# A change to a kernel

A Trainium2 kernel in raw Bass. Each change is traced through the code before it is run; then its result is given, and at the end why.

## The inputs

From the reference program:

~~~python
D_MODEL = 2048
BATCH = 1
SEQ = 256
DEPTH = 1
CHUNK = 64
EPS = 1e-6
SSM_EXPAND = 2
D_INNER = SSM_EXPAND * D_MODEL
SSM_HEAD_DIM = 64
SSM_HEADS = D_INNER // SSM_HEAD_DIM
SSM_GROUPS = 8
SSM_HPG = SSM_HEADS // SSM_GROUPS
SSM_STATE = 128
SSM_CONV = 4
CONV_DIM = D_INNER + 2 * SSM_GROUPS * SSM_STATE
ATTN_HEAD_DIM = 128
ATTN_Q_HEADS = 16
ATTN_KV_HEADS = 4
ATTN_QPK = ATTN_Q_HEADS // ATTN_KV_HEADS
ATTN_SCALE = ATTN_HEAD_DIM ** -0.5
IDX_HEADS = 16
IDX_HEAD_DIM = 64
IDX_SCALE = (IDX_HEAD_DIM ** -0.5) * (IDX_HEADS ** -0.5)
TOPK_MAX = 256
Q_BLOCK = 128
N_BRANCHES = 2
D_FF = 2 * D_MODEL
FFN_CONV = 3
IN_SPLITS = (D_INNER, CONV_DIM, SSM_HEADS,
             ATTN_Q_HEADS * ATTN_HEAD_DIM, ATTN_KV_HEADS * ATTN_HEAD_DIM, ATTN_KV_HEADS * ATTN_HEAD_DIM,
             IDX_HEADS * IDX_HEAD_DIM, IDX_HEAD_DIM, IDX_HEADS,
             N_BRANCHES * D_MODEL)
D_IN_PROJ = sum(IN_SPLITS)
kernel_name = "hybrid_ssd_dsa_gated_sandwich"
def setup_inputs(seed: int = 0) -> dict:
    key = jax.random.key(seed)
    ks = jax.random.split(key, 24)
    f32 = jnp.float32
    nrm = lambda k, shape, fan_in: jax.random.normal(k, shape, f32) * (fan_in ** -0.5)
    gain = lambda k: 1.0 + 0.02 * jax.random.normal(k, (DEPTH, D_MODEL), f32)
    dt0 = jnp.exp(jax.random.uniform(ks[9], (DEPTH, SSM_HEADS), f32) * (math.log(0.1) - math.log(0.001)) + math.log(0.001))
    dt_bias = dt0 + jnp.log(-jnp.expm1(-dt0))
    a_log = jnp.log(jax.random.uniform(ks[10], (DEPTH, SSM_HEADS), f32, 1.0, 16.0))
    return {
        "x": jax.random.normal(ks[0], (BATCH, SEQ, D_MODEL), f32),
        "norm_mix_pre": gain(ks[1]),
        "norm_mix_post": gain(ks[2]),
        "norm_ffn_pre": gain(ks[3]),
        "norm_ffn_post": gain(ks[4]),
        "w_in": nrm(ks[5], (DEPTH, D_MODEL, D_IN_PROJ), D_MODEL),
        "b_gate": 0.01 * jax.random.normal(ks[6], (DEPTH, N_BRANCHES * D_MODEL), f32),
        "conv_xbc_w": nrm(ks[7], (DEPTH, SSM_CONV, CONV_DIM), SSM_CONV),
        "conv_xbc_b": 0.01 * jax.random.normal(ks[8], (DEPTH, CONV_DIM), f32),
        "dt_bias": dt_bias,
        "a_log": a_log,
        "d_skip": 1.0 + 0.02 * jax.random.normal(ks[11], (DEPTH, SSM_HEADS), f32),
        "ssm_norm": 1.0 + 0.02 * jax.random.normal(ks[12], (DEPTH, D_INNER), f32),
        "w_ssm_out": nrm(ks[13], (DEPTH, D_INNER, D_MODEL), D_INNER),
        "w_attn_out": nrm(ks[14], (DEPTH, ATTN_Q_HEADS * ATTN_HEAD_DIM, D_MODEL), ATTN_Q_HEADS * ATTN_HEAD_DIM),
        "w_mix_out": nrm(ks[15], (DEPTH, D_MODEL, D_MODEL), D_MODEL),
        "w_up": nrm(ks[16], (DEPTH, D_MODEL, 2 * D_FF), D_MODEL),
        "conv_ffn_w": nrm(ks[17], (DEPTH, FFN_CONV, 2 * D_FF), FFN_CONV),
        "conv_ffn_b": 0.01 * jax.random.normal(ks[18], (DEPTH, 2 * D_FF), f32),
        "w_down": nrm(ks[19], (DEPTH, D_FF, D_MODEL), D_FF),
    }
def setup_inputs(seed=0):
    import zlib
    import numpy as np
    out = dict(_drawn_inputs(seed))
    spreads = {}
    factors = {'norm_mix_post': 3.354,
     'norm_ffn_pre': 3.55,
     'norm_ffn_post': 4.975,
     'b_gate': 8.0,
     'conv_xbc_b': 5.074,
     'd_skip': 5.215,
     'ssm_norm': 3.513,
     'conv_ffn_b': 7.095}
    for name, (base, spread) in spreads.items():
        noise = np.random.default_rng([zlib.crc32(name.encode()), seed]).standard_normal(out[name].shape)
        drawn = base * np.exp(spread * noise) if base else spread * noise
        out[name] = __import__('jax').numpy.asarray(drawn.astype(out[name].dtype))
    for name, factor in factors.items():
        out[name] = (out[name] * factor).astype(out[name].dtype)
    return out
~~~

## The kernel

This version passes the check below. Parts that the changes do not touch are left out, as marked.

~~~python
from contextlib import ExitStack
import concourse.bass as bass
from concourse import mybir
F32 = mybir.dt.float32
F32R = mybir.dt.float32r
BF16 = mybir.dt.bfloat16
ALU = mybir.AluOpType
ACT = mybir.ActivationFunctionType
AXIS = mybir.AxisListType
P = 128
T = 256
D = 2048
KT = D // P
D_INNER, D_FF = 4096, 4096
GROUPS, HPG, HEAD, STATE = 8, 8, 64, 128
HEADS = GROUPS * HPG
GX = D_INNER // GROUPS // P
QH, KVH = 16, 4
IDXH = 16
TOPK = 64
EPS = 1e-6
ATTN_SCALE = float(P) ** -0.5
IDX_SCALE = (64.0 ** -0.5) * (16.0 ** -0.5)
NONE = -1e30
TAKEN = -3e38
# ... lines 26 to 36 left out
PAR = {}
_at = 0
for _name, _n in (("mix_pre", 16), ("ffn_pre", 16), ("gate_b", 32), ("xbc_b", 48), ("ssm_norm", 32),
                  ("ffn_b", 64), ("xbc_w", 192), ("ffn_w", 192)):
    PAR[_name] = _at
    _at += _n
PAR_ROWS = _at
PAR["skip"] = 5 * P
PAR_COLS = 5 * P + 32
HALF, TILE = {}, {}
_h = _t = 0
for _name, _halves, _tiles in (("Q", 136, 34), ("S", 320, 80), ("G", 128, 32), ("O", 192, 32), ("M", 64, 8),
                               ("U", 256, 64), ("D", 128, 8)):
    HALF[_name], TILE[_name] = _h, _t
    _h += _halves
    _t += _tiles
HALVES = _h
LEAD = 3
LOADS, EXTRA_LOADS = 2, 2
MISC_Q = 3 + IDXH
MISC_S = 9
MISC_G = MISC_Q + GROUPS * MISC_S
PAR_LOADS = 12
X_CHUNK = 512
H_TURNS = [()] + [(2 * j + 4, 2 * j + 5) for j in range(1, 6)] + [(), ()]
WIDE = 512
H2_TURNS = [range(6)] + [(2 * j + 4, 2 * j + 5) for j in range(1, 6)] + [(), ()]
class Links:
    def __init__(self, eng, sem):
        self.eng, self.sem, self.n, self.shift, self.per = eng, sem, 0, 0, 0
    def link(self, ins):
        ins.then_inc(self.sem, 1)
        self.n += 1
        return self.n
    def linked(self, mark=None):
        self.eng.wait_ge(self.sem, (self.n if mark is None else mark) + self.shift)
    def enter(self, i, first, per):
        self.start, self.per, self.shift = self.n, per, (i - first) * per
    def leave(self, turns):
        assert self.n - self.start == self.per, (self.n - self.start, self.per)
        self.n, self.shift = self.start + self.per * turns, 0
def build(nc, x, norm_mix_pre, norm_mix_post, norm_ffn_pre, norm_ffn_post, w_in, b_gate, conv_xbc_w,
          conv_xbc_b, dt_bias, a_log, d_skip, ssm_norm, w_ssm_out, w_attn_out, w_mix_out, w_up,
          conv_ffn_w, conv_ffn_b, w_down, out):
    ctx = ExitStack()
    with ctx:
        def sem(name):
            return ctx.enter_context(nc.semaphore(name))
        ARENA = 207 * 1024 + 512
        base = (nc.sbuf_base + 63) // 64 * 64
        ctx.enter_context(nc.sbuf_tensor("arena", [P, ARENA // 4], F32))
        K = 1024
        def place(name, shape, dt, at):
            size = 2 if dt == BF16 else 4
            for s in shape[1:]:
                size *= s
            at = (at + 31) // 32 * 32
            assert at + size <= ARENA, name
            return nc.alloc_sbuf_tensor_at(name, shape, dt, offset=base + at), at + size
        RH, RY, RO, RG = 0, 32 * K, 96 * K, 128 * K
        RR = 160 * K
# ... lines 98 to 176 left out
        bank = [ctx.enter_context(nc.psum_tensor(f"bank{b}", [P, 512], F32)) for b in range(8)]
# ... lines 178 to 180 left out
        main_out, tile_out = sem("main_out"), sem("tile_out")
        misc_ready, misc_read = sem("misc_ready"), sem("misc_read")
        x_in = [sem("x_in0"), sem("x_in1")]
        mix_in, mix_mm, mix_out = sem("mix_in"), sem("mix_mm"), sem("mix_out")
# ... lines 185 to 193 left out
        staged_attn, staged_ssd = sem("staged_attn"), sem("staged_ssd")
# ... lines 195 to 208 left out
        def col(name, n):
            at = PAR[name] + n
            return par[:, at:at + 1] if isinstance(at, int) else par[:, bass.ds(at, 1)]
        def tile_of(tensor, n):
            if isinstance(n, int):
                return tensor[:, n, :]
            return tensor[:, bass.ds(n, 1), :].rearrange("p a t -> p (a t)")
        def rows_of(a):
            return a.rearrange("a (t p) -> (a t) p" if len(a.shape) == 2 else "a k (t p) -> (a k t) p", p=P)
# ... lines 218 to 232 left out
            def slot_free(u):
                sp.wait_ge(lo_done, 2 * u - 6)
            def plain(w, m, c, u, s):
                if not isinstance(u, int) or u >= 4:
                    slot_free(u)
                for k in (1, 0):
                    sp.dma_start(raw[:, s, 2 * k:2 * k + 2, :],
                                 w[:, 4 * m + 2 * k:4 * m + 2 * k + 2, bass.ds(c, 256)]).then_inc(raw_in[s], 16)
            def two(w, m, g, u, s):
                slot_free(u)
                for k in range(2):
                    src = w[:, 4 * m:4 * m + 4, k, bass.ds(g, 1), :].rearrange("p t g c -> p t (g c)")
                    sp.dma_start(raw[:, s, :, P * k:P * k + P], src).then_inc(raw_in[s], 16)
            def wide(w, m, c, u, s):
                slot_free(u)
                for k in range(2):
                    sp.dma_start(raw[:, s, 2 * k:2 * k + 2, :].rearrange("p a c -> p (a c)"),
                                 w[:, 2 * m + k:2 * m + k + 1, bass.ds(c, WIDE)].rearrange("p a c -> p (a c)")).then_inc(
                                     raw_in[s], 16)
# ... lines 252 to 302 left out
        def _(pool):
# ... lines 304 to 334 left out
            cs_dram = nc.dram_tensor("cs_dram", (HEADS, T), F32, kind="Internal").ap()
# ... lines 336 to 338 left out
            def spread_rows(i, q):
                src = cs_dram[bass.ds(i * HPG + 4 * q, 4), :].partition_broadcast(P)
                pool.dma_start(cs_rows[:, 4 * q:4 * q + 4, 0:T], src).then_inc(rows_in[q], 16)
                pool.dma_start(cs_rows[:, 4 * q:4 * q + 4, T:3 * P], src[:, :, P:T]).then_inc(rows_in[q], 16)
            def stage_attention(i):
                for a in range(2):
                    pool.tensor_copy(q_st[:, a, :], tile_of(q_t, i * 2 + a))
                pool.tensor_copy(k_st[:], tile_of(k_t, i // 2))
                pool.tensor_copy(v_st[:], tile_of(v_tok, i // 2)).then_inc(staged_attn, 1)
            def stage_ssd(i):
                for s in range(2):
                    at = (lambda a: a[:, s, i * HPG:i * HPG + HPG]) if isinstance(i, int) else (
                        lambda a: a[:, s, bass.ds(i * HPG, HPG)])
                    pool.tensor_copy(dt_st[:, s, :], at(dw_tok))
                    last = pool.tensor_copy(ncs_st[:, s, :], at(ncs_tok))
                last.then_inc(staged_ssd, 1)
            for q in range(2):
                spread_rows(0, q)
            pool.wait_ge(tile_out, 20)
            stage_attention(0)
            stage_ssd(0)
            with pool.Fori(1, GROUPS) as i:
                pool.wait_ge(misc_ready, i * MISC_S + (MISC_Q - MISC_S + 7))
                stage_attention(i)
                for q in range(2):
                    pool.wait_ge(dec_done, i * HPG + (4 * q + 4 - HPG))
                    spread_rows(i, q)
                stage_ssd(i)
            with pool.Fori(0, GROUPS) as i:
                for n in range(3):
                    pool.wait_ge(sq_done, i * 4 + (n + 2))
                    if n:
                        pool.wait_ge(sq_added, i * 3 + n)
                    pool.tensor_tensor(sq_sum[:], sq[:, 0, :] if n == 0 else sq_sum[:], sq[:, (n + 1) % 2, :],
                                       ALU.add).then_inc(sq_added, 1)
            pool.wait_ge(half_used, HALF["M"])
            for s in range(2):
                pool.dma_start(x_again[:, s, :], x_view[:, s, :]).then_inc(x_again_in, 16)
            pool.dma_start(mix_gain[:], norm_mix_post.rearrange("a d -> (a d)").partition_broadcast(P)).then_inc(gain_in[0], 16)
            pool.wait_ge(half_used, HALF["U"])
            pool.dma_start(ffn_gain[:], norm_ffn_post.rearrange("a d -> (a d)").partition_broadcast(P)).then_inc(gain_in[1], 16)
        @block.scalar
        def _(act):
            links = Links(act, act_link)
            link, linked = links.link, links.linked
            act.dma_start(mix_rows[:], rows_of(norm_mix_pre)).then_inc(mix_in, 16)
            def split(i, per, c):
                slot, m = (c // 2) % 4, c % 2
                if m == 0:
                    act.wait_ge(raw_in[slot], i * (LOADS * 2 * per) + 16 * (LOADS * (c // 8 + 1) + (EXTRA_LOADS if c >= 8 else 0)))
                if not isinstance(i, int) or i * per + c >= 4:
                    act.wait_ge(half_used, i * per + (c - 3))
                act.activation(w_hi[:, c % 4, :, :], raw[:, slot, 2 * m:2 * m + 2, :], ACT.Copy).then_inc(hi_done, 1)
            def main_copy(i, halves, tiles, h, n, b):
                act.wait_ge(half_used, i * halves + (h + 1))
                if not isinstance(i, int) or i * tiles + n >= 2:
                    act.wait_ge(tile_out, i * tiles + (n - 1))
                act.activation(tmp[:, n % 2, :], bank[b][:, 0:T], ACT.Copy).then_inc(main_out, 1)
            def x_scaled(q):
                at = slice(X_CHUNK * q, X_CHUNK * q + X_CHUNK)
                act.activation(x_rows[:, 0, at], x_rows[:, 0, at], ACT.Copy,
                               scale=stat[:, 0, 10:11]).then_inc(xn_act, 1)
            def h_hi_of(kt):
                act.wait_ge(h_mm, kt + 1)
                act.activation(h_s[:, kt, 0:T], bank[4 + kt % 4][:, 0:T], ACT.Copy,
                               scale=col("mix_pre", kt)).then_inc(h_hi, 1)
# ... lines 405 to 426 left out
            for p in range(9):
                for j in range(8):
# ... lines 429 to 432 left out
                    split(0, 0, h + LEAD)
                    if p == 2 and j == 0:
                        act.wait_ge(small_in, 32)
                        act.activation(small[:, 2:3], small[:, 1:2], ACT.Exp).then_inc(dt_step, 1)
                    if p == 2 and j == 1:
                        act.wait_ge(dt_step, 3)
                        act.activation(dtv[:, 1, :], dtv[:, 0, :], ACT.Abs).then_inc(dt_step, 1)
                        act.wait_ge(dt_step, 4)
                        act.activation(dtv[:, 2, :], dtv[:, 1, :], ACT.Exp, scale=-1.0).then_inc(dt_step, 1)
                    if p == 2 and j == 3:
                        act.wait_ge(dt_step, 6)
                        act.activation(dtv[:, 4, :], dtv[:, 3, :], ACT.Ln).then_inc(dt_step, 1)
                    if 4 <= p < 8 and j % 2 == 1:
                        c = 4 * (p - 4) + j // 2
                        act.wait_ge(misc_ready, 3 + c + 1)
                        if c >= 2:
                            act.wait_ge(scored, c - 1)
                        act.activation(rel[:, c % 2, :], bank[5 + c % 2][:, 0:3 * P], ACT.Relu).then_inc(misc_read, 1)
                    if p == 8 and j == 2:
                        act.wait_ge(par_mm, 1)
                        act.activation(par[:, KT:4 * P], bank[6][:, KT:4 * P], ACT.Copy)
# ... lines 454 to 464 left out
            H, N = HALF["S"], TILE["S"]
            def attention_exp(i, a):
                act.wait_ge(lg_done, i * 2 + (a + 1))
                act.activation(prob[:, 0:P], lg[:, 0:P], ACT.Exp, bias=stats[:, 2:3], accum_out=stats[:, 4:5])
                act.activation(prob[:, P:3 * P], lg[:, P:3 * P], ACT.Exp, bias=stats[:, 3:4],
                               accum_out=stats[:, 5:6]).then_inc(exp_done, 1)
            def attention_pt(i, a):
                act.wait_ge(misc_ready, i * MISC_S + (MISC_Q + (2, 6)[a]))
                act.activation(prob_t[:], misc[:, 0:3 * P], ACT.Copy).then_inc(misc_read, 1)
            def attention_hi(i, a):
                act.wait_ge(misc_ready, i * MISC_S + (MISC_Q + (3, 7)[a]))
                n = i * 2 + a
                dst = o_s[:, n, 0:T] if isinstance(n, int) else o_s[:, bass.ds(n, 1), 0:T].rearrange("p a t -> p (a t)")
                act.activation(dst, misc[:, 0:T], ACT.Copy).then_inc(o_hi, 1)
            def first_tap(i, k, tile):
                for t in range(2):
                    act.wait_ge(tile_out, i * 10 + (N + 2 * k + t + 1))
                    act.activation(cc[:, t, :], upad[:, t, 3:3 + T], ACT.Identity, scale=col("xbc_w", tile[t] + 3 * 48),
                                   bias=col("xbc_b", tile[t])).then_inc(tap_first, 1)
            def conv_tanh(i, k):
                for t in range(2):
                    act.wait_ge(taps, i * 6 + (2 * k + t + 1))
                    act.activation(th[:, t, :], cc[:, t, :], ACT.Tanh).then_inc(tanhs, 1)
            def z_tanh(i, k):
                for t in range(2):
                    act.wait_ge(tile_out, i * 10 + (N + 2 * k + t + 1))
                    act.activation(th[:, t, :], upad[:, t, 3:3 + T], ACT.Tanh, scale=0.5).then_inc(tanhs, 1)
            def decays(i, r):
                if r == 0:
                    act.wait_ge(staged_ssd, i + 1)
                if r % 4 == 0:
                    act.wait_ge(rows_masked, i * 2 + (r // 4 + 1))
                if r >= 2:
                    act.wait_ge(mt_done, i * HPG + (r - 1))
                act.activation(dec[:, r % 2, 0:T], cs_rows[:, r, 0:T], ACT.Exp, bias=ncs_st[:, 0, r:r + 1])
                act.activation(dec[:, r % 2, T:3 * P], cs_rows[:, r, T:3 * P], ACT.Exp,
                               bias=ncs_st[:, 1, r:r + 1]).then_inc(dec_done, 1)
            with act.Fori(0, GROUPS) as i:
                for j in range(40):
# ... lines 504 to 507 left out
                        attention_pt(i, 0)
                    if j == 9:
                        attention_hi(i, 0)
                    if j == 8:
                        first_tap(i, 0, (i + 32, i + 40))
                    if j == 10:
                        conv_tanh(i, 0)
                    if j == 14:
                        attention_exp(i, 1)
                    if j == 15:
                        act.wait_ge(misc_ready, i * MISC_S + (MISC_Q + 5))
                        act.activation(cb[:], misc[:, 0:3 * P], ACT.Copy).then_inc(misc_read, 1)
                    if j == 17:
                        attention_pt(i, 1)
                    if j == 16:
                        first_tap(i, 1, (i * 4, i * 4 + 1))
                    if j == 18:
                        conv_tanh(i, 1)
                    if j == 20:
                        attention_hi(i, 1)
                    if j == 24:
                        first_tap(i, 2, (i * 4 + 2, i * 4 + 3))
                    if j == 27:
                        conv_tanh(i, 2)
                    if 20 <= j < 36 and j % 2 == 0:
                        decays(i, (j - 20) // 2)
                    if j == 32:
                        z_tanh(i, 3)
                    if j % 8 == 7:
                        k = j // 8
                        for t in range(2):
                            main_copy(i, 40, 10, H + j, N + 2 * k + t, (2 * k + t) % 5)
                z_tanh(i, 4)
            H, N = HALF["G"], TILE["G"]
            with act.Fori(0, GROUPS) as i:
                for j in range(16):
                    split(i, 16, H + j + LEAD)
                    if j < 4:
                        if j == 0:
                            act.wait_ge(gated, i * 4 + 4)
                        if j >= 2:
                            act.wait_ge(sq_added, i * 3 + 1)
                        act.activation(sq[:, j % 2, :], tile_of(y_raw, i * 4 + j), ACT.Square).then_inc(sq_done, 1)
                    if j == 7:
                        act.wait_ge(misc_ready, i + (MISC_G + 1))
                        act.activation(rms[:], misc[:, 0:T], ACT.Sqrt, scale=1.0 / 512,
                                       bias=eps[:, 0:1]).then_inc(misc_read, 1)
                    if 10 <= j < 14:
                        act.wait_ge(yn_done, i * 4 + (j - 9))
                        dst = y_s[:, bass.ds(i * 4 + (j - 10), 1), 0:T].rearrange("p a t -> p (a t)")
# ... lines 558 to 562 left out
            H, N = HALF["O"], TILE["O"]
            def merged_hi(i):
                for t in range(2):
                    act.wait_ge(yn_done, i * 2 + (33 + t))
                    dst = h_s[:, 2 * i + t, 0:T] if isinstance(i, int) else (
                        h_s[:, bass.ds(i * 2 + t, 1), 0:T].rearrange("p a t -> p (a t)"))
                    act.activation(dst, yn[:, t, :], ACT.Copy, scale=0.5).then_inc(yn_hi, 1)
            def branch_turn(i, before):
                for j in range(24):
                    split(i, 24, H + j + LEAD)
                    if before is not None and j == 3:
                        merged_hi(before)
                    if j in (2, 4, 6, 8):
# ... lines 576 to 586 left out
            H, N = HALF["M"], TILE["M"]
            def wide_sq(i, per, h, n, k, use, junk):
                act.wait_ge(half_used, i * per + (h + 1))
                for t in range(2):
                    q = i * 4 + (2 * k + t)
                    act.wait_ge(main_out, i * 4 + (n + 2 * k + t))
                    dst = stat[:, use, q:q + 1] if isinstance(q, int) else stat[:, use, bass.ds(q, 1)]
                    act.activation(junk[:], bank[2 * k + t][:], ACT.Square, accum_out=dst).then_inc(main_out, 1)
            def root(use):
                act.wait_ge(summed, use + 1)
                act.activation(stat[:, use, 10:12], stat[:, use, 8:10], ACT.Sqrt, scale=1.0 / D,
                               bias=eps[:, 0:1]).then_inc(rooted, 1)
            def load_root():
                act.activation(eps[:, 4:5], eps[:, 0:1], ACT.Sqrt)
# ... lines 601 to 615 left out
            def h2_hi_of(kt):
                act.wait_ge(h2_mm, kt + 1)
                act.activation(o_s[:, kt, 0:T], bank[4 + kt % 4][:, 0:T], ACT.Copy,
                               scale=col("ffn_pre", kt)).then_inc(h2_hi, 1)
            H, N = HALF["U"], TILE["U"]
            def ffn_first(f, k):
                for t in range(2):
                    act.wait_ge(tile_out, f * 2 + (N + t + 1))
                    act.activation(fcc[:, t, :], fpad[:, k, t, 2:2 + T], ACT.Identity,
                                   scale=col("ffn_w", f + (2 * 64 + 32 * t)), bias=col("ffn_b", f + 32 * t)).then_inc(f_first, 1)
            def ffn_gelu(f):
                act.wait_ge(f_taps, f * 2 + 1)
                act.activation(fg[:], fcc[:, 0, :], ACT.Gelu_apprx_tanh).then_inc(f_gelu, 1)
            def ffn_hi(f):
                act.wait_ge(f_act, f + 1)
                dst = y_s[:, f, 0:T] if isinstance(f, int) else y_s[:, bass.ds(f, 1), 0:T].rearrange("p a t -> p (a t)")
                act.activation(dst, fa[:], ACT.Copy).then_inc(f_hi, 1)
            def ffn_turn(i, peeled):
                for k in range(2):
                    f = i * 2 + (k - 1)
                    for j in range(8):
                        if peeled and k == 0:
                            for kt in H2_TURNS[j]:
                                h2_hi_of(kt)
                        split(i, 16, H + 8 * k + j + LEAD)
                        if not (peeled and k == 0):
                            if j == 0:
                                ffn_first(f, 1 - k)
# ... lines 644 to 655 left out
            H, N = HALF["D"], TILE["D"]
            def down_turn(i, last):
                for k in range(2):
                    for j in range(32):
                        if not last or 32 * k + j + LEAD < 64:
                            split(i, 64, H + 32 * k + j + LEAD)
                    wide_sq(i, 64, H + 32 * k + 31, N, k, 2, ffn_junk)
# ... lines 663 to 668 left out
        def _(dve):
            links = Links(dve, dve_link)
            link, linked = links.link, links.linked
            def lo(i, per, c):
                dve.wait_ge(hi_done, i * per + (c + 1))
                dve.tensor_tensor(w_lo[:, c % 4, :, :], raw[:, (c // 2) % 4, 2 * (c % 2):2 * (c % 2) + 2, :],
                                  w_hi[:, c % 4, :, :].bitcast(F32), ALU.subtract).then_inc(lo_done, 1)
            def evac(i, per, n, b, dst):
                dve.wait_ge(main_out, i * per + (n + 1))
                dve.tensor_tensor(dst, bank[b][:, T:2 * T], tmp[:, n % 2, :], ALU.add).then_inc(tile_out, 1)
            def x_scaled(q):
                at = slice(X_CHUNK * q, X_CHUNK * q + X_CHUNK)
                dve.tensor_scalar(x_rows[:, 1, at], x_rows[:, 1, at], stat[:, 0, 11:12], None,
                                  ALU.mult).then_inc(xn_dve, 1)
            def h_lo_of(kt):
                dve.wait_ge(h_hi, kt + 1)
                dve.scalar_tensor_tensor(out=h_s[:, kt, T:2 * T], in0=bank[4 + kt % 4][:, 0:T], scalar=col("mix_pre", kt),
                                         in1=h_s[:, kt, 0:T].bitcast(F32), op0=ALU.mult, op1=ALU.subtract).then_inc(h_split, 1)
# ... lines 687 to 729 left out
            def transposed_v(use, tiles):
                dve.wait_ge(misc_ready, use + 1)
                dve.tensor_copy(v_tok[:, tiles:tiles + 2, :].rearrange("p a t -> p (a t)"), misc[:]).then_inc(misc_read, 1)
            for p in range(9):
                for j in range(8):
# ... lines 735 to 745 left out
                    if p == 3 and j == 7:
                        dve.wait_ge(misc_ready, 3)
                        link(dve.tensor_copy(dw_tok[:], misc[:, 0:T].rearrange("p (s c) -> p s c", s=2)))
                        dve.tensor_scalar(ncs_tok[:], misc[:, T:T + P].rearrange("p (s c) -> p s c", s=2), -1.0, None,
                                          ALU.mult).then_inc(misc_read, 1)
                        linked()
                        link(dve.tensor_scalar(dw_tok[:, :, 64:80], dw_tok[:, :, 64:80], IDX_SCALE, None, ALU.mult))
                    if p == 3 and j == 4:
                        transposed_v(1, 2)
                    if 4 <= p < 8 and j % 2 == 1:
                        c = 4 * (p - 4) + j // 2
                        dve.wait_ge(misc_read, 3 + c + 1)
                        if c:
                            dve.wait_ge(scored, c)
# ... lines 760 to 764 left out
                        dve.scalar_tensor_tensor(out=score[:, P:3 * P], in0=rel[:, c % 2, P:3 * P],
                                                 scalar=dw_tok[:, 1, 64 + c:65 + c], in1=score[:, P:3 * P],
                                                 op0=ALU.mult, op1=ALU.add).then_inc(scored, 1)
                    if p == 8 and j == 0:
                        dve.wait_ge(scored, IDXH)
                        dve.memset(score[0:64, 64:P], NONE)
                        link(dve.memset(score[0:64, P + 192:3 * P], NONE))
                        dve.wait_ge(skip_in, 16)
                        dve.tensor_copy(par_rows[0:32, 5, :].rearrange("p (w c) -> p w c", w=2),
                                        skip2[:].rearrange("p (w a) -> p w a", a=1).to_broadcast([32, 2, HEAD])).then_inc(skip_rows, 1)
                    if p == 8 and j == 4:
                        dve.wait_ge(par_out, 1)
                        for name, n in (("xbc_w", 192), ("xbc_b", 48), ("gate_b", 32)):
# ... lines 778 to 805 left out
            H, N = HALF["S"], TILE["S"]
            def attention_logits(i, a):
                use = i * MISC_S + (MISC_Q + (1, 4)[a])
                for n, (c0, c1) in enumerate(((0, P), (P, 3 * P))):
                    last = dve.tensor_tensor_reduce(out=lg[:, c0:c1], in0=misc[:, c0:c1], in1=score[:, c0:c1],
                                                    scale=ATTN_SCALE, scalar=TAKEN, op0=ALU.add, op1=ALU.max,
                                                    accum_out=stats[:, n:n + 1])
                last.then_inc(misc_read, 1)
                dve.wait_ge(misc_read, use)
                dve.tensor_scalar(stats[:, 2:4], stats[:, 0:2], -1.0, None, ALU.mult).then_inc(lg_done, 1)
            def attention_norm(i, a):
                dve.wait_ge(exp_done, i * 2 + (a + 1))
                link(dve.reciprocal(stats[:, 6:8], stats[:, 4:6]))
                linked()
                dve.tensor_scalar(prob[:, 0:P], prob[:, 0:P], stats[:, 6:7], None, ALU.mult)
                dve.tensor_scalar(prob[:, P:3 * P], prob[:, P:3 * P], stats[:, 7:8], None,
                                  ALU.mult).then_inc(prob_done, 1)
            def attention_lo(i, a):
                n = i * 2 + a
                part = (lambda c: o_s[:, n, c:c + T]) if isinstance(n, int) else (
                    lambda c: o_s[:, bass.ds(n, 1), c:c + T].rearrange("p a t -> p (a t)"))
                dve.wait_ge(o_hi, i * 2 + (a + 1))
                dve.tensor_tensor(part(T), misc[:, 0:T], part(0).bitcast(F32), ALU.subtract).then_inc(misc_read, 1)
            def conv_taps(i, k, tile):
                mark = [0, 0]
                for n in (2, 1, 0):
                    for t in range(2):
                        if n == 2:
                            dve.wait_ge(tap_first, i * 6 + (2 * k + t + 1))
                        else:
                            linked(mark[t])
                        ins = dve.scalar_tensor_tensor(out=cc[:, t, :], in0=upad[:, t, n:n + T],
                                                       scalar=col("xbc_w", tile[t] + n * 48), in1=cc[:, t, :],
                                                       op0=ALU.mult, op1=ALU.add)
                        if n:
                            mark[t] = link(ins)
                        else:
                            ins.then_inc(taps, 1)
            def conv_silu(i, k, dsts):
                for t in range(2):
                    dve.wait_ge(tanhs, i * 10 + (2 * k + t + 1))
                    dve.scalar_tensor_tensor(out=dsts[t], in0=th[:, t, :], scalar=1.0, in1=cc[:, t, :],
                                             op0=ALU.add, op1=ALU.mult).then_inc(silus, 1)
            def z_silu(i, k):
                for t in range(2):
                    dve.wait_ge(tanhs, i * 10 + (2 * k + t + 1))
                    dve.scalar_tensor_tensor(out=zs[:, 2 * (k - 3) + t, :], in0=th[:, t, :], scalar=1.0,
                                             in1=upad[:, t, 3:3 + T], op0=ALU.add, op1=ALU.mult).then_inc(silus, 1)
            def gating(i, q):
                dve.wait_ge(silus, i * 10 + (7 + q))
                dve.wait_ge(y_out, i * 4 + (q + 1))
                dve.scalar_tensor_tensor(out=tile_of(y_raw, i * 4 + q), in0=yx[:, q, :], scalar=0.5, in1=zs[:, q, :],
                                         op0=ALU.mult, op1=ALU.mult).then_inc(gated, 1)
            def x_dt(i, half):
                dve.wait_ge(misc_ready, i * MISC_S + (MISC_Q + 8 + half))
                dve.wait_ge(staged_ssd, i + 1)
                dt4 = dt_st[:, :, 4 * half:4 * half + 4].rearrange("p s (r a) -> p s r a", a=1)
                dve.tensor_tensor(xdt[:, :, T * half:T * half + T].rearrange("p s (r c) -> p s r c", r=4),
                                  misc[:].rearrange("p (s r c) -> p s r c", s=2, r=4),
                                  dt4.to_broadcast([P, 2, 4, HEAD]), ALU.mult).then_inc(misc_read, 1)
            def mask_rows(i, q):
                dve.wait_ge(rows_in[q], i * 32 + 32)
                blocks = cs_rows[:, 4 * q:4 * q + 4, :].rearrange("p r (n c) -> p r n c", n=3)[:, :, 0:3:2, :]
                mask = tri[:].rearrange("p (r n c) -> p r n c", r=1, n=1).to_broadcast([P, 4, 2, P])
                dve.tensor_tensor(blocks, blocks, mask, ALU.add).then_inc(rows_masked, 1)
            def weights_of_head(i, r):
                dve.wait_ge(dec_done, i * HPG + (r + 1))
                if r == 0:
                    dve.wait_ge(misc_read, i * MISC_S + (MISC_Q + 5))
                if r >= 4 and r % 2 == 0:
                    dve.wait_ge(y_mm, i * 4 + (r // 2 - 1))
                dve.tensor_tensor((mt, mt_b)[r // 2 % 2][:, r % 2, :], dec[:, r % 2, :], cb[:], ALU.mult).then_inc(mt_done, 1)
            def y_tile(i, q):
                dve.wait_ge(y_mm, i * 4 + (q + 1))
                dve.scalar_tensor_tensor(out=yx[:, q, :], in0=xc[:, q, :], scalar=col("skip", i * 4 + q),
                                         in1=y_ps[q % 2][:, 0:T], op0=ALU.mult, op1=ALU.add).then_inc(y_out, 1)
            with dve.Fori(0, GROUPS) as i:
                links.enter(i, 0, 14)
                for j in range(40):
                    if j in (1, 13):
                        dve.wait_ge(misc_ready, i * MISC_S + (MISC_Q + (1 if j == 1 else 4)))
                    lo(i, 40, H + j + LEAD)
                    if j == 1:
# ... lines 889 to 891 left out
                    if j == 10:
                        attention_lo(i, 0)
                    if j == 9:
                        conv_taps(i, 0, (i + 32, i + 40))
                    if j == 13:
                        attention_logits(i, 1)
                    if j == 11:
                        conv_silu(i, 0, (bc[:, 0, :], bc[:, 1, :]))
                    if j == 15:
                        attention_norm(i, 1)
                    if j == 17:
                        conv_taps(i, 1, (i * 4, i * 4 + 1))
                    if j == 19:
                        conv_silu(i, 1, (xc[:, 0, :], xc[:, 1, :]))
                    if j == 21:
                        attention_lo(i, 1)
                    if j in (15, 24):
                        mask_rows(i, j // 24)
                    if j == 23:
                        x_dt(i, 0)
                    if j == 26:
                        conv_taps(i, 2, (i * 4 + 2, i * 4 + 3))
                    if j == 28:
                        conv_silu(i, 2, (xc[:, 2, :], xc[:, 3, :]))
                    if j == 31:
                        x_dt(i, 1)
                    if 21 <= j < 37 and j % 2 == 1:
                        weights_of_head(i, (j - 21) // 2)
                    if j in (27, 31, 35, 39):
                        y_tile(i, (j - 27) // 4)
                    if j == 33:
                        z_silu(i, 3)
                    if j in (34, 35):
                        gating(i, j - 34)
                    if j % 8 == 7:
                        k = j // 8
                        for t in range(2):
                            evac(i, 10, N + 2 * k + t, (2 * k + t) % 5, upad[:, t, 3:3 + T])
                z_silu(i, 4)
                gating(i, 2)
                gating(i, 3)
            links.leave(GROUPS)
            H, N = HALF["G"], TILE["G"]
            def scaled(dst_t, src, scale_col):
                dve.scalar_tensor_tensor(out=yn[:, dst_t, :], in0=src, scalar=scale_col, in1=rstd[:],
                                         op0=ALU.mult, op1=ALU.mult).then_inc(yn_done, 1)
            with dve.Fori(0, GROUPS) as i:
                links.enter(i, 0, 1)
                for j in range(16):
                    lo(i, 16, H + j + LEAD)
                    if j == 8:
                        dve.wait_ge(misc_read, i + (MISC_G + 1))
                        link(dve.reciprocal(rstd[:], rms[:]))
                        linked()
# ... lines 946 to 958 left out
            H, N = HALF["O"], TILE["O"]
            def gated_branch(i, b):
                for t in range(2):
                    n = 2 * b + t
                    g = tile_of(gate, i * 2 + (16 * b + t))
                    dve.wait_ge(tile_out, i * 4 + (N + n + 1))
                    dve.wait_ge(gate_tanh, i * 4 + (n + 1))
                    link(dve.scalar_tensor_tensor(out=g, in0=g, scalar=1.0, in1=yn[:, t, :], op0=ALU.add, op1=ALU.mult))
            def merge(i):
                linked()
                for t in range(2):
                    dve.tensor_tensor(yn[:, t, :], tile_of(gate, i * 2 + t), tile_of(gate, i * 2 + (16 + t)),
                                      ALU.add).then_inc(yn_done, 1)
            def merged_lo(i):
                for t in range(2):
                    dve.wait_ge(yn_hi, i * 2 + (33 + t))
                    part = (lambda c: h_s[:, 2 * i + t, c:c + T]) if isinstance(i, int) else (
                        lambda c: h_s[:, bass.ds(i * 2 + t, 1), c:c + T].rearrange("p a t -> p (a t)"))
                    dve.scalar_tensor_tensor(out=part(T), in0=yn[:, t, :], scalar=0.5, in1=part(0).bitcast(F32),
                                             op0=ALU.mult, op1=ALU.subtract).then_inc(m_split, 1)
            def branch_turn(i, before):
                for j in range(24):
# ... lines 981 to 988 left out
                    if j in (15, 23):
                        b = j // 16
                        for t in range(2):
                            if j == 15 and before is not None:
                                dve.wait_ge(m_split, before * 2 + (t + 1))
                            if j == 23:
# ... lines 995 to 1006 left out
            H, N = HALF["M"], TILE["M"]
            def wide_gain(i, per, n, b, gain, k):
                for t in range(2):
                    dve.wait_ge(main_out, i * per + (n + t + 1))
                    at = i * (2 * WIDE) + WIDE * k
                    dve.tensor_tensor(gained[:, t, bass.ds(at, WIDE)], bank[b + t][:], gain[:, bass.ds(at, WIDE)],
                                      ALU.mult).then_inc(tile_out, 1)
            def inverse(use, squares):
                squares()
                dve.tensor_reduce(stat[:, use, 8:10], stat[:, use, 0:8].rearrange("p (n t) -> p t n", t=2), AXIS.X,
                                  ALU.add).then_inc(summed, 1)
                dve.wait_ge(rooted, use + 1)
                dve.reciprocal(stat[:, use, 12:14], stat[:, use, 10:12]).then_inc(inverted, 1)
                dve.wait_ge(inverted, use + 1)
# ... lines 1021 to 1038 left out
            def h2_lo_of(kt):
                dve.wait_ge(h2_hi, kt + 1)
                dve.scalar_tensor_tensor(out=o_s[:, kt, T:2 * T], in0=bank[4 + kt % 4][:, 0:T], scalar=col("ffn_pre", kt),
                                         in1=o_s[:, kt, 0:T].bitcast(F32), op0=ALU.mult, op1=ALU.subtract).then_inc(h2_split, 1)
            link(dve.memset(fpad[:, :, :, 0:2], 0.0))
            H, N = HALF["U"], TILE["U"]
# ... lines 1045 to 1059 left out
            def ffn_product(f):
                dve.wait_ge(f_gelu, f + 1)
                dve.wait_ge(f_taps, f * 2 + 2)
                dve.tensor_tensor(fa[:], fg[:], fcc[:, 1, :], ALU.mult).then_inc(f_act, 1)
            def ffn_lo(f):
                part = (lambda c: y_s[:, f, c:c + T]) if isinstance(f, int) else (
                    lambda c: y_s[:, bass.ds(f, 1), c:c + T].rearrange("p a t -> p (a t)"))
                dve.wait_ge(f_hi, f + 1)
                dve.tensor_tensor(part(T), fa[:], part(0).bitcast(F32), ALU.subtract).then_inc(act_split, 1)
            def ffn_turn(i, peeled):
                for k in range(2):
                    f = i * 2 + (k - 1)
                    for j in range(8):
                        if peeled and k == 0:
                            for kt in H2_TURNS[j]:
                                h2_lo_of(kt)
                        lo(i, 16, H + 8 * k + j + LEAD)
                        if not (peeled and k == 0):
                            if j == 1:
                                ffn_conv(f, 1 - k)
# ... lines 1080 to 1093 left out
            H, N = HALF["D"], TILE["D"]
            def down_turn(i, last):
                for k in range(2):
                    for j in range(32):
                        if not last or 32 * k + j + LEAD < 64:
                            lo(i, 64, H + 32 * k + j + LEAD)
                    wide_gain(i, 4, N + 2 * k, 2 * k, ffn_gain, k)
# ... lines 1101 to 1112 left out
        def _(pe):
            def half(i, per, c, src, k0, b0, b1, start):
                pe.wait_ge(lo_done, i * per + (c + 1))
                for k in range(2):
                    for t, b in enumerate((b0, b1)):
                        w = (c % 4, k, slice(P * t, P * t + P))
                        pe.matmul(bank[b][:], w_hi[:, w[0], w[1], w[2]], src[:, k0 + k, :],
                                  start=start and k == 0, stop=False, skip_group_check=True)
                        last = pe.matmul(bank[b][:, T:2 * T], w_lo[:, w[0], w[1], w[2]], src[:, k0 + k, 0:T],
                                         start=False, stop=True, skip_group_check=True)
                last.then_inc(half_used, 1)
            def wide_half(i, per, c, src, kt, b):
                pe.wait_ge(lo_done, i * per + (c + 1))
                hi = w_hi[:, c % 4, :, :].rearrange("p k c -> p (k c)")
                low = w_lo[:, c % 4, :, :].rearrange("p k c -> p (k c)")
                for t in range(2):
                    for w, at in ((hi, 0), (low, 0), (hi, T)):
                        last = pe.matmul(bank[b + t][:], src[:, kt, at + P * t:at + P * t + P], w,
                                         start=kt == 0 and w is hi and at == 0, stop=True, skip_group_check=True)
                last.then_inc(half_used, 1)
            def mm(o, a, b, start=True):
                return pe.matmul(o, a, b, start=start, stop=True, skip_group_check=True)
            def h_bank(kt):
                if kt >= 4:
                    pe.wait_ge(h_split, kt - 3)
                if kt % 4 == 0:
                    if kt < 12:
                        pe.wait_ge(xn_act, kt // 4 + 1)
                        pe.wait_ge(xn_dve, kt // 4 + 1)
                    else:
                        pe.wait_ge(xn_pool, 2)
                for s in range(2):
                    last = pe.transpose(bank[4 + kt % 4][:, P * s:P * s + P], x_rows[:, s, P * kt:P * kt + P], ident[:])
                last.then_inc(h_mm, 1)
# ... lines 1147 to 1151 left out
            for p in range(9):
                if p >= 2:
                    pe.wait_ge(tile_out, 2 * p - 2)
                for j in range(8):
# ... lines 1156 to 1158 left out
                    half(0, 0, 8 * p + j, h_s, 2 * j, b, b + 1, j == 0)
                    if p == 0 and j < 6:
                        for kt in (2 * j + 4, 2 * j + 5):
                            h_bank(kt)
                    if (p, j) in ((2, 2), (3, 2)):
                        pe.wait_ge(tile_out, 2 * p)
                        if p == 3:
                            pe.wait_ge(misc_read, 1)
                        for t in range(2):
                            for s in range(2):
# ... lines 1169 to 1171 left out
                    if (p, j) == (3, 6):
                        pe.wait_ge(misc_read, 2)
                        pe.wait_ge(dt_step, 17)
                        for s in range(2):
# ... lines 1176 to 1179 left out
                        last.then_inc(misc_ready, 1)
                    if 4 <= p < 8 and j % 4 == 0:
                        c = 4 * (p - 4) + j // 2
                        pe.wait_ge(misc_read, 3 + c)
                        pe.wait_ge(tile_out, 2 * p)
                        q = q_idx[:, (p - 1) % 2, j // 4, :]
# ... lines 1186 to 1190 left out
                    if (p, j) == (8, 1):
                        pe.wait_ge(par_in, 16 * PAR_LOADS)
                        pe.wait_ge(skip_rows, 1)
                        pe.wait_ge(misc_read, 3 + IDXH)
                        for b in range(4):
                            pe.transpose(bank[6][:, P * b:P * b + P], par_rows[:, b, :], ident[:])
# ... lines 1197 to 1204 left out
            H, N = HALF["S"], TILE["S"]
            def misc_free(i, use):
                pe.wait_ge(misc_read, i * MISC_S + (MISC_Q + use))
            def logits(i, a):
                misc_free(i, (0, 3)[a])
                if a == 0:
                    pe.wait_ge(staged_attn, i + 1)
                mm(misc[:, 0:P], q_st[:, a, 0:P], k_st[:, 0:P])
                mm(misc[:, P:3 * P], q_st[:, a, P:T], k_st[:], False).then_inc(misc_ready, 1)
            def probs_t(i, a):
                misc_free(i, (1, 5)[a])
                pe.wait_ge(prob_done, i * 2 + (a + 1))
                for n in range(3):
                    last = pe.transpose(misc[:, P * n:P * n + P], prob[:, P * n:P * n + P], ident[:])
                last.then_inc(misc_ready, 1)
            def values(i, a):
                misc_free(i, (2, 6)[a])
                mm(misc[:, 0:T], v_st[:, 0:P], prob_t[:, 0:T])
                mm(misc[:, P:T], v_st[:, P:T], prob_t[:, T:3 * P], False).then_inc(misc_ready, 1)
            def c_b(i):
                misc_free(i, 4)
                pe.wait_ge(silus, i * 10 + 2)
                mm(misc[:, 0:T], bc[:, 0, 0:P], bc[:, 1, :])
                mm(misc[:, T:3 * P], bc[:, 0, P:T], bc[:, 1, P:T], False).then_inc(misc_ready, 1)
            def x_tok(i, half_):
                misc_free(i, 7 + half_)
                pe.wait_ge(silus, i * 10 + (4 + 2 * half_))
                for s in range(2):
                    for t in range(2):
                        last = pe.transpose(misc[:, T * s + P * t:T * s + P * t + P],
                                            xc[:, 2 * half_ + t, P * s:P * s + P], ident[:])
                last.then_inc(misc_ready, 1)
            def y_of_heads(i, q):
                pe.wait_ge(mt_done, i * HPG + (2 * q + 2))
                if q % 2 == 0:
                    pe.wait_ge(misc_read, i * MISC_S + (MISC_Q + 8 + q // 2))
                if q >= 2:
                    pe.wait_ge(y_out, i * 4 + (q - 1))
                weights = (mt, mt_b)[q % 2]
                for s, c, at in ((0, 0, 0), (1, T, P)):
                    for r in range(2):
                        head = HEAD * (2 * q + r)
                        last = mm(y_ps[q % 2][64 * r:64 * r + 64, at:T], xdt[:, s, head:head + HEAD],
                                  weights[:, r, c:c + T - at], s == 0)
                last.then_inc(y_mm, 1)
            with pe.Fori(0, GROUPS) as i:
                for k in range(5):
                    pe.wait_ge(tile_out, i * 10 + (N + 2 * k - (2 if k < 2 else 3)))
                    for m in range(8):
                        j = 8 * k + m
                        half(i, 40, H + j, h_s, 2 * m, 2 * k % 5, (2 * k + 1) % 5, m == 0)
                        if j == 0:
                            logits(i, 0)
                        if j == 5:
                            probs_t(i, 0)
                        if j == 8:
                            values(i, 0)
                        if j == 12:
                            logits(i, 1)
                        if j == 14:
                            c_b(i)
                        if j == 16:
                            probs_t(i, 1)
                        if j == 19:
                            values(i, 1)
                        if j == 22:
                            x_tok(i, 0)
                        if j == 30:
                            x_tok(i, 1)
                        if j in (26, 30, 34, 38):
                            y_of_heads(i, (j - 26) // 4)
            H, N = HALF["G"], TILE["G"]
            with pe.Fori(0, GROUPS) as i:
                for k in range(2):
                    pe.wait_ge(tile_out, i * 4 + (N + 2 * k - 2))
                    for j in range(8):
                        half(i, 16, H + 8 * k + j, h_s, 2 * j, 2 * k, 2 * k + 1, j == 0)
                        if k == 0 and j == 6:
                            pe.wait_ge(sq_added, i * 3 + 3)
                            pe.wait_ge(misc_read, i + MISC_G)
                            mm(misc[:, 0:T], ones[:], sq_sum[:]).then_inc(misc_ready, 1)
            H, N = HALF["O"], TILE["O"]
            pe.wait_ge(y_split, 32)
            with pe.Fori(0, 8) as i:
                pe.wait_ge(tile_out, i * 4 + (N - 2))
                for j in range(16):
                    half(i, 24, H + j, y_s, 2 * j, 0, 1, j == 0)
                pe.wait_ge(tile_out, i * 4 + N)
                for j in range(8):
                    half(i, 24, H + 16 + j, o_s, 2 * j, 2, 3, j == 0)
            H, N = HALF["M"], TILE["M"]
            with pe.Fori(0, 2) as i:
                for k in range(2):
                    pe.wait_ge(tile_out, i * 4 + (N + 2 * k - 2))
                    for j in range(16):
# ... lines 1300 to 1302 left out
            def h2_bank(kt):
                if kt >= 4:
                    pe.wait_ge(h2_split, kt - 3)
                for t in range(2):
                    last = mm(bank[4 + kt % 4][:, P * t:P * t + P], x2[:, t, P * kt:P * kt + P], diag2[:, t, :])
                last.then_inc(h2_mm, 1)
# ... lines 1309 to 1311 left out
            H, N = HALF["U"], TILE["U"]
            def up_turn(i, first):
                for k in range(2):
                    pe.wait_ge(tile_out, i * 4 + (N + 2 * k - 2))
                    for j in range(8):
                        if first and k == 0:
                            pe.wait_ge(h2_split, 2 * j + 2)
                        half(i, 16, H + 8 * k + j, o_s, 2 * j, 2 * k, 2 * k + 1, j == 0)
                        if first and k == 0 and j < 6:
                            for kt in (2 * j + 4, 2 * j + 5):
                                h2_bank(kt)
# ... lines 1323 to 1325 left out
            H, N = HALF["D"], TILE["D"]
# ... lines 1327 to 1333 left out
_INS = ["x", "norm_mix_pre", "norm_mix_post", "norm_ffn_pre", "norm_ffn_post", "w_in", "b_gate", "conv_xbc_w",
        "conv_xbc_b", "dt_bias", "a_log", "d_skip", "ssm_norm", "w_ssm_out", "w_attn_out", "w_mix_out", "w_up",
        "conv_ffn_w", "conv_ffn_b", "w_down"]
def kernel(**inputs):
# ... lines 1338 to 1342 left out
    for name in _INS:
        a = np.ascontiguousarray(inputs[name])
        arrays[f"in_{name}"] = a
        args.append(nc.dram_tensor(f"in_{name}", a.shape, mybir.dt.from_np(a.dtype), kind="ExternalInput").ap())
    args.append(nc.dram_tensor("out", (1, T, D), F32, kind="ExternalOutput").ap())
# ... lines 1348 to 1351 left out
~~~

## The check

Each version is built for the chip and then run in the instruction-level simulator with its race detector on. The run must end, and the outputs must be finite and agree with the reference within bounds. A version can fail by a data race, a semaphore race, a deadlock, NaN or inf, wrong values, a read of memory that it has not written, or a refusal by the build. The simulator fills memory that was never written with NaN and refuses most reads of bytes that still belong to an earlier tile.

## Change 1, to the kernel above

~~~diff
--- before.py
+++ after.py
@@ -58,6 +58,9 @@
 MISC_G = MISC_Q + GROUPS * MISC_S
 PAR_LOADS = 12
 X_CHUNK = 512
+DECAYS = (20, 22, 24, 26, 28, 30, 32, 34)
+HEAD_WEIGHTS = (21, 23, 25, 27, 31, 32, 33, 35)
+Y_TILES = (30, 31, 38, 39)
 H_TURNS = [()] + [(2 * j + 4, 2 * j + 5) for j in range(1, 6)] + [(), ()]
 WIDE = 512
 H2_TURNS = [range(6)] + [(2 * j + 4, 2 * j + 5) for j in range(1, 6)] + [(), ()]
@@ -529,8 +532,8 @@
                         first_tap(i, 2, (i * 4 + 2, i * 4 + 3))
                     if j == 27:
                         conv_tanh(i, 2)
-                    if 20 <= j < 36 and j % 2 == 0:
-                        decays(i, (j - 20) // 2)
+                    if j in DECAYS:
+                        decays(i, DECAYS.index(j))
                     if j == 32:
                         z_tanh(i, 3)
                     if j % 8 == 7:
@@ -913,12 +916,12 @@
                         conv_taps(i, 2, (i * 4 + 2, i * 4 + 3))
                     if j == 28:
                         conv_silu(i, 2, (xc[:, 2, :], xc[:, 3, :]))
-                    if j == 31:
+                    if j == 34:
                         x_dt(i, 1)
-                    if 21 <= j < 37 and j % 2 == 1:
-                        weights_of_head(i, (j - 21) // 2)
-                    if j in (27, 31, 35, 39):
-                        y_tile(i, (j - 27) // 4)
+                    if j in HEAD_WEIGHTS:
+                        weights_of_head(i, HEAD_WEIGHTS.index(j))
+                    if j in Y_TILES:
+                        y_tile(i, Y_TILES.index(j))
                     if j == 33:
                         z_silu(i, 3)
                     if j in (34, 35):
@@ -1271,8 +1274,9 @@
                             x_tok(i, 0)
                         if j == 30:
                             x_tok(i, 1)
-                        if j in (26, 30, 34, 38):
-                            y_of_heads(i, (j - 26) // 4)
+                        if j in (29, 37):
+                            for q in range(2):
+                                y_of_heads(i, (j - 29) // 4 + q)
             H, N = HALF["G"], TILE["G"]
             with pe.Fori(0, GROUPS) as i:
                 for k in range(2):
~~~

### Trace

Step 1. The hunks in order.
- Constants: DECAYS repeats the old even turns 20..34. HEAD_WEIGHTS and Y_TILES hold new DVE turns.
- ACT: `if j in DECAYS` keeps decays(r) at j = 20 + 2r. It touches dec, cs_rows, ncs_st and dec_done.
- DVE: x_dt(i, 1) moves from j = 31 to 34 (misc, dt_st, xdt, misc_read). Weights r = 0..3 stay at 21, 23, 25, 27; r = 4..7 move from 29, 31, 33, 35 to 31, 32, 33, 35 (dec, cb, mt, mt_b, mt_done). y_tile moves from 27, 31, 35, 39 to 30, 31, 38, 39 (y_ps, xc, yx, y_out).
- PE: y_of_heads moves from 26, 30, 34, 38 to pairs at 29 and 37 (y_ps, mt, xdt, y_mm).

Step 2. PE arguments. `(j - 29) // 4 + q` gives 0, 1 at j = 29 and 2, 3 at j = 37. Each q runs once, so y_mm still rises by 4 per turn of the loop. DVE tuples: HEAD_WEIGHTS has eight entries and Y_TILES four, so mt_done rises by 8 and y_out by 4, as before.

Step 3. How far the engines are apart. DVE turn j does `lo(i, 40, H + j + LEAD)`, which needs the ACT split of turn j. That split waits for half_used H + j, so PE half j-1 is done. PE half j needs only DVE turn j-3. This spacing is used for the deadlock question.

Step 4. Can the new order deadlock? PE at 29, q = 0 and 1, needs mt_done 2 and 4 (DVE 23 and 27) and misc_read MISC_Q+8 (x_dt 0, DVE 23): all are at least two turns back. DVE 30 y_tile(0) needs y_mm 1 from PE 29. DVE 31, r = 4, needs y_mm 1 and dec_done 5 (ACT 28). ACT 32 decays(6) needs mt_done 5, from DVE 31. DVE 32, r = 5, needs dec_done 6 (ACT 30). DVE 33, r = 6, needs dec_done 7 (ACT 32) and y_mm 2. ACT 34 decays(7) needs mt_done 6, from DVE 32. DVE 35, r = 7, needs dec_done 8. PE 37 needs mt_done 6 and 8, misc_read MISC_Q+9 (DVE 34), and y_out 1 and 2 (DVE 30, 31). DVE 38 and 39 need y_mm 3 and 4. Every edge points backwards; no cycle.

Step 5. Are y_ps and the weights buffers safe? q = 2 and 3 wait `y_out` 1 and 2 before reusing y_ps[0] and y_ps[1]. Weights r = 4 waits y_mm 1 before rewriting mt, and r = 6 waits y_mm 2 before mt_b. The next turn's r = 0 waits misc_read MISC_Q+5, which follows c_b on PE, itself after the earlier y matmuls; the TensorE page of the Trainium skill says matmuls complete in program order. The y_ps definition is left out, so its banks are not guessed at. gating 0 and 1 at 34 and 35 have y_out 1 and 2 from DVE 30 and 31. These are closed.

Step 6. x_dt(i, 1) at 34, against PE. It waits misc_ready MISC_Q+9, given by x_tok(i, 1) at PE 30, and writes xdt columns 256..511. PE at q = 2 waits misc_read MISC_Q+9 before reading them. Misc itself is next overwritten by logits of the following turn behind `misc_free(i, 0)`, which counts all nine reads. Both directions are held.

Step 7. x_dt(i, 1) also reads dt_st: `dt4 = dt_st[:, :, 4 * half:4 * half + 4]`. Who rewrites dt_st, and what keeps that after this read? The writer is Pool's stage_ssd, `pool.tensor_copy(dt_st[:, s, :], at(dw_tok))`, one buffer with no alternation. `staged_ssd >= i + 1` in x_dt protects only the write-before-read direction.

Step 8. The Pool loop for its turn 1, following DVE turn 0. Its waits are misc_ready `1*9 + (MISC_Q - 9 + 7)` = MISC_Q+7 (values(0, 1), PE 19), then dec_done 4 and dec_done 8 for q = 0 and 1. Then spread_rows only starts DMAs; nothing in the printed loop waits on rows_in. stage_ssd(1) follows and writes dt_st.
So the release for dt_st is dec_done = 8, meaning decays(0, 7) complete. That function waits `mt_done >= r - 1` = 6, which is weights r = 5.

Step 9. Before the change: at DVE j = 31 the code ran x_dt(i, 1) and then weights r = 5. So mt_done 6, then dec_done 8, then Pool all came behind x_dt's read on the DVE queue. The order was carried by that placement.
After: weights r = 5 is at j = 32, while x_dt(i, 1) is at j = 34, two turns later. decays(7) needs mt_done 6 from turn 32. The split that precedes it at ACT 34 needs only PE half 33, hence DVE turn 30. Nothing on the way to dec_done 8 requires DVE turn 34.

Step 10. Is there some other edge from x_dt(0, 1) to stage_ssd(1)? x_dt increments misc_read to MISC_Q+9; Pool does not wait on misc_read there. misc_ready MISC_Q+7 is from PE 19, long before. dec_done 8 does not depend on weights r = 6 or 7. DVE's `lo` at 34 needs hi_done from the ACT split in turn 34, which sits just before decays(7): decays(7) and x_dt run side by side. No edge exists. Pool writes all 8 columns of dt_st[:, s, :], while DVE reads columns 4..7 of it. The architecture page of the Trainium skill says engines run in parallel, ordered only by semaphores, so this pair is unordered.

Step 11. Trips. The pair exists for DVE turns 0..6 against Pool turns 1..7; a middle one is Pool 4 with dec_done 32 against x_dt(3, 1). After turn 7 Pool stages nothing, so the last trip is clean. x_dt(i, 0) at 23 remains ahead of r = 5. ncs_st is read by decays only, which dec_done 8 covers; cs_rows likewise.

Step 12. Remaining: xc is rewritten by DVE in the next turn, behind that turn's `linked()` waits, which cover y_tile 3, and behind x_dt's misc_ready waits, which cover the x_tok transposes. dec[r % 2] is reused behind mt_done r-1 for r >= 2, and for r = 0 and 1 behind rows_masked. No further fault appears.

Step 13. Weighing. Counts, deadlock and PSUM reuse hold. The moved read of dt_st lost its order against Pool's stage_ssd, on every schedule and already in the first turn. If the write lands early, values would also be wrong, but the race detector should meet the unordered pair first. The forecast is a data race on dt_st between Pool's copy and DVE's x_dt(i, 1).

Verdict before the run: it fails with a data race (chance of passing: 5 in 100).

### Result

The version failed with a data race.

~~~text
RaceCondition: Single-core race (core 0)
WRITE(dt_st_107) without proper synchronization with prior op READ(dt_st_107) which is DVE instruction #388, but this WRITE is only synchronized with DVE instructions through #382.
Prior Instruction I-4979 : DVE TensorTensor wait:S[staged_ssd]>=R[DVE_tmp_4787] out=[dt.float32@xdt_113_set+256:[[1024, 128], [512, 2], [1, 256]]] in=[dt.float32@bank5_set:[[512, 128], [1, 512]], dt.float32@dt_st_107_set+4:[[16, 128], [8, 2], [1, 4], [0, 64]]] op=AluOpType.mult  update:S[misc_read]++1
Current Instruction I-1568 :  PL TensorCopy out=[dt.float32@dt_st_107_set:[[16, 128], [1, 8]]] in=[dt.float32@dw_tok_96_set:R[Pool_tmp_1571][[256, 128], [1, 8]]] 
~~~

## Trying a fix

Step 10 found it: the READ is `x_dt(i, 1)` on `dt_st` (DVE #388), the WRITE is Pool's `stage_ssd`, ordered only through #382. The repair must make Pool wait for that read. Its `misc_read` increment already exists, so the new placements can stay.

~~~diff
--- before.py
+++ after.py
@@ -367,4 +367,5 @@
                     pool.wait_ge(dec_done, i * HPG + (4 * q + 4 - HPG))
                     spread_rows(i, q)
+                pool.wait_ge(misc_read, i * MISC_S + MISC_Q)
                 stage_ssd(i)
             with pool.Fori(0, GROUPS) as i:
~~~

In Pool turn i the count `i * MISC_S + MISC_Q` is the ninth read of turn i - 1, the increment of `x_dt(i - 1, 1)`, so the copy follows the read. The next increment comes only after PE's `misc_free(i, 0)` on the same count, so it follows the counted ones. `x_dt(i - 1, 1)` needs only the earlier staging, so no cycle forms. What remains is a race in left-out lines or one that this fault hid; passing is likely. Chance of passing: 93 in 100.

The patched version passed the check.

The run confirms that the added wait orders `stage_ssd(i)` after `x_dt(i - 1, 1)`, and that no second fault showed; the patched version was not run on a chip. It cures the fault and keeps every new placement. In Pool's turns 1 to 7 the copies into `ncs_st`, which that read does not touch, also wait until the read ends, as they did in the kernel before the change.

## Why change 1 failed

The deciding rule is from the Trainium skill's architecture overview: engines run in parallel and are ordered only by semaphores, so unsynchronised access to the same memory is a real hazard. Before the change, DVE's queue order put the read ahead of the `mt_done` increment of weights r = 5, which leads through `decays(7)` and `dec_done` 8 to Pool's release. The change puts the read behind that increment. A chip could therefore read the next group's `dt_st` values (not run).

The trace in hindsight. The forecast was right. Steps 7 to 10 decided it, and they hold.

One slip lies in step 11: "ncs_st is read by decays only, which dec_done 8 covers; cs_rows likewise". DVE's `mask_rows` also reads and writes `cs_rows`; `decays` waits for `rows_masked`, so the cover still holds.

The patched version's pass supports the deadlock, y_ps and weights-buffer findings in the simulator. Step 5 left the y_ps banks open because their definition is left out.

To carry over. When a read of a buffer that another engine rewrites is moved later on its engine, follow the writer's release back to the exact instruction on the reading engine. Check that the read still stands before it in queue order, both being compute instructions, or that another semaphore wait holds the writer until the read is done.
